# A change to a kernel

A Trainium2 kernel in Tile. Each change is traced through the code before it is run; then its result is given, and at the end why.

## The inputs

From the reference program:

~~~python
D_MODEL = 1024
BATCH = 1
SEQ = 256
DEPTH = 1
CONV_DIM = D_MODEL
CONV_KERNEL = 31
SSM_EXPAND = 2
SSM_DIM = SSM_EXPAND * D_MODEL
SSM_HEAD_DIM = 64
SSM_HEADS = SSM_DIM // SSM_HEAD_DIM
SSM_GROUPS = 4
SSM_STATE = 128
SSM_CONV = 4
SSM_CHUNK = 128
SSM_BC = 2 * SSM_GROUPS * SSM_STATE
FFN_DIM = 2816
FFN_CONV = 3
DN_ALPHA = (2 * DEPTH) ** 0.25
DN_BETA = (8 * DEPTH) ** -0.25
LN_EPS = 1e-5
RMS_EPS = 1e-5
IN_SIZES = (2 * CONV_DIM, SSM_DIM, SSM_DIM + SSM_BC, SSM_HEADS, D_MODEL, D_MODEL)
IN_DIM = sum(IN_SIZES)
MOBA_HEADS = 8
MOBA_HEAD_DIM = 64
MOBA_BLOCK = 256
MOBA_TOPK = 3
MOBA_Q_CHUNK = 64
DIFF_HEADS = 4
DIFF_HEAD_DIM = 64
ATTN_Q_BLOCK = 128
ROPE_THETA = 10000.0
N_GROUPS = 4
EXPERTS_PER_GROUP = 8
N_EXPERTS = N_GROUPS * EXPERTS_PER_GROUP
EXPERT_TOPK = 2
D_EXPERT = 512
NORM_EPS = 1e-6
NEG_INF = -1e30
MOBA_WIDTH = MOBA_HEADS * MOBA_HEAD_DIM
DIFF_QK_WIDTH = DIFF_HEADS * 2 * DIFF_HEAD_DIM
DIFF_V_WIDTH = DIFF_HEADS * 2 * DIFF_HEAD_DIM
def setup_inputs(seed=0):
    out = dict(first_inputs(seed))
    for name, value in second_inputs(seed + 1).items():
        if name != "x":
            out[name + "_2"] = value
    return out
def setup_inputs(seed=0):
    import zlib
    import numpy as np
    out = dict(_drawn_inputs(seed))
    spreads = {}
    factors = {'conv_dw_b': 6.866,
     'conv_ln_g': 5.606,
     'conv_ln_b': 8.0,
     'ssm_conv_b': 8.0,
     'ssm_d': 8.0,
     'ssm_norm_w': 3.841,
     'ffn_dw_b': 6.535,
     'b_ada_2': 2.769,
     'norm1_g_2': 8.0,
     'lambda_q1_2': 6.506,
     'lambda_k1_2': 5.391,
     'lambda_k2_2': 5.193,
     'diff_subln_g_2': 8.0,
     'norm2_g_2': 4.307,
     'b_group_2': 6.414,
     'b_expert_2': 8.0,
     'final_g_2': 2.947}
    for name, (base, spread) in spreads.items():
        noise = np.random.default_rng([zlib.crc32(name.encode()), seed]).standard_normal(out[name].shape)
        drawn = base * np.exp(spread * noise) if base else spread * noise
        out[name] = jnp.asarray(drawn.astype(out[name].dtype))
    for name, factor in factors.items():
        out[name] = (out[name] * factor).astype(out[name].dtype)
    return out
~~~

## The kernel

This version passes the check below. Parts that the changes do not touch are left out, as marked.

~~~python
import math
from contextlib import ExitStack
import numpy as np
import concourse.bass as bass
import concourse.tile as tile
from concourse import mybir
from concourse._compat import with_exitstack
from concourse.masks import make_identity
F32 = mybir.dt.float32
F32R = mybir.dt.float32r
BF16 = mybir.dt.bfloat16
U32 = mybir.dt.uint32
I32 = mybir.dt.int32
AF = mybir.ActivationFunctionType
ALU = mybir.AluOpType
AX = mybir.AxisListType
PSUM = bass.MemoryType.PSUM
P = 128
T = 256
D = 1024
KD = 8
NH = 32
NE = 32
CAP = 64
UNIT = 2048
HALF = 1024
HL = 4
RING, RINGX, RINGA, RINGC, RINGB = 5, 8, 2, 2, 2
FFN = 2816
CK = 31
LN_EPS = 1e-5
RMS_EPS = 1e-5
NORM_EPS = 1e-6
ALPHA = 2.0 ** 0.25
LAM_INIT = 0.8 - 0.6 * math.exp(-0.3 * 0)
NEG = -1e30
WARM = 25
GENERAL = 10
PMC = 6
def _units():
    u = []
    def chan(name, src, col, n, kt=8):
        step = min(n, UNIT // kt)
        for j in range(n // step):
            u.append((f"{name}{j}", src, 0, kt, col + step * j, step))
    def tok(name, src, col, kt):
        for k in range(0, kt, 4):
            u.append((f"{name}_{k // 4}", src, k, min(4, kt - k), col, 512))
    for j in range(4):
        chan(f"glu{j}a", "w_in", 256 * j, 256)
        chan(f"glu{j}g", "w_in", 1024 + 256 * j, 256)
    xb = 4096
    for g in range(4):
        u.append((f"bc{g}", "w_in", 0, 8, (xb + 2048 + 128 * g, xb + 2560 + 128 * g), 256))
        chan(f"xs{g}", "w_in", xb + 512 * g, 512)
        tok(f"z{g}", "w_in", 2048 + 512 * g, 8)
    chan("ga", "w_in", 7200, 1024)
    chan("gb", "w_in", 8224, 1024)
    chan("ws", "w_ssm_out", 0, 1024, 16)
    chan("wc", "w_conv_out", 0, 1024)
    for n in range(2):
        tok(f"wo{n}", "w_o", 512 * n, 8)
# ... lines 63 to 79 left out
OFFSET = {}
# ... lines 81 to 112 left out
def layout(inp):
# ... lines 114 to 121 left out
    ex = np.empty((NE, 3, 2, P, UNIT), np.float32)
    for i, n in enumerate(("w_gate_2", "w_up_2")):
        ex[:, i] = sq[n].reshape(NE, 2, 4, P, 512).transpose(0, 1, 3, 2, 4).reshape(NE, 2, P, UNIT)
    ex[:, 2] = sq["w_down_2"].reshape(NE, 4, P, 2, 512).transpose(0, 3, 2, 1, 4).reshape(NE, 2, P, UNIT)
    out["experts"] = ex.reshape(-1)
    for key, group in (("pp", PP), ("pp2", PP2)):
        cols = []
        for n, width in group:
            v = sq[n]
            if n in ("conv_dw_w", "ssm_conv_w", "ffn_dw_w"):
                v = v.reshape(v.shape[0], -1, P).transpose(2, 1, 0).reshape(P, width)
            else:
                v = v.reshape(width, P).T
            cols.append(v)
        out[key] = np.ascontiguousarray(np.concatenate(cols, axis=1))
    out["rs"] = np.concatenate([sq[n].reshape(-1) for n, _ in RS])[None]
    out["rows"] = np.stack([sq[n].reshape(-1) for n in ROWS])
    out["final_g"] = np.ascontiguousarray(sq["final_g_2"].reshape(8, P).T)
    inv = (1.0 / (np.float32(10000.0) ** (np.arange(0, 64, 2, dtype=np.float32) / np.float32(64)))).astype(np.float32)
    ang = np.arange(T, dtype=np.float32)[:, None] * inv[None, :]
    c, s = np.cos(ang).astype(np.float32), np.sin(ang).astype(np.float32)
    out["rope"] = np.concatenate([c, c, -s, s], axis=1)
    return out
class Act:
# ... lines 146 to 156 stand in the diff
    V, S, G, PE = nc.vector, nc.scalar, nc.gpsimd, nc.tensor
    const = ctx.enter_context(tc.tile_pool(name="const", bufs=1, reuse_waits="tile"))
    ring = ctx.enter_context(tc.tile_pool(name="ring", bufs=RING, reuse_waits="tile"))
    tmp = ctx.enter_context(tc.tile_pool(name="tmp", bufs=2, reuse_waits="tile"))
    mm = ctx.enter_context(tc.tile_pool(name="mm", bufs=4, space=PSUM))
    sm = ctx.enter_context(tc.tile_pool(name="sm", bufs=2, space=PSUM))
    ss = ctx.enter_context(tc.tile_pool(name="ss", bufs=2, space=PSUM))
    ehl = ctx.enter_context(ExitStack())
    hl = ehl.enter_context(tc.tile_pool(name="hl", bufs=HL, reuse_waits="tile"))
    dense = ctx.enter_context(ExitStack())
    dcon = dense.enter_context(tc.tile_pool(name="dcon", bufs=1, reuse_waits="tile"))
    def after(ins):
        return tc.issue_after(ins) if ins is not None else ExitStack()
    def bank(pool, name):
        return pool.tile([P, 512], F32, tag="b", name=name)
    def stream(name):
        if name in ready:
            return ready[name][0], name
        off, kt, n = OFFSET[name]
        w = ring.tile([P, UNIT], F32, tag="w", name=f"w_{name}")
        src = I["stream"][off:off + P * kt * n].rearrange("(p m) -> p m", p=P)
        nc.sync.dma_start(w[:, :kt * n], src)
# ... lines 179 to 182 left out
    res = const.tile([P, 2, D], F32, name="res")
# ... lines 184 to 195 left out
    def row(name, pool):
        r = pool.tile([P, D], F32, tag="row", name=f"r_{name}", bufs=2)
        i = ROWS.index(name)
        nc.sync.dma_start(r, I["rows"][i:i + 1, :].to_broadcast([P, D]))
        return r
    def rsqrt(out, in_, scale, eps):
        n = out.free_size()
        first = V.tensor_scalar(out, in_, scale, eps, op0=ALU.mult, op1=ALU.add).ins
# ... lines 204 to 208 left out
    def mode_of(name):
        return modes.get(name, 3)
    sg_pool = dense.enter_context(tc.tile_pool(name="sg", bufs=2, reuse_waits="tile"))
    ada_pool = sg_pool
    def split(h, l, f):
        a = S.activation(h, f, AF.Copy)
        return a.ins, V.tensor_tensor(l, f, h.bitcast(F32), op=ALU.subtract).ins
    def split_act(a, kt, step=4):
        for k in range(0, kt, step):
            s = slice(k, min(kt, k + step))
# ... lines 219 to 221 left out
    def passes(w, name):
        if name in ready:
            return ready.pop(name)[1]
# ... lines 225 to 234 left out
        for i, (ks, cs) in enumerate(cuts):
# ... lines 236 to 238 left out
            got.append((ks, cs, [("h", h), ("l", h), ("h", l)]))
# ... lines 240 to 247 left out
    def gemm_chan(names, x, pool=mm, between={}):
        c, banks, put, last = 0, [], None, None
        for name in names:
            w, _ = stream(name)
            ps_ = passes(w, name)
            for i in range(w.shape[2] // P):
                if c % 2 == 0:
                    banks.append(bank(pool, f"ps_{name}_{i}").rearrange("p (c t) -> p c t", c=2))
                o = banks[-1][:, c % 2, :]
                if c in between:
                    with after(last):
# ... lines 259 to 261 left out
                for j, (k, part, wp) in enumerate(m):
                    with after(put):
                        last = PE.matmul(o, wp, getattr(x, part)[:, k, :],
                                         start=(j == 0), stop=(j == len(m) - 1)).ins
        return banks
    def gemm_tok(name, x, ktot, pool=mm, early=0):
# ... lines 268 to 274 left out
        for u in range(0, ktot, 4):
            w, nm = stream(f"{name}_{u // 4}")
            us.append((u, w.shape[1], passes(w, nm)))
# ... lines 278 to 286 left out
    def to_chan(src, evac, name, kt=8):
        for k in range(0, kt, 2):
            b = bank(sm, f"tr_{name}_{k}").rearrange("p (c t) -> p c t", c=2)
            for c in range(2):
                for t in range(2):
                    m = PE.transpose(b[:, c, t * P:(t + 1) * P], src(t, k + c), ident).ins
            evac(k, b)
        return m
    def affine_split(a, scale, bias, name):
        def evac(k, ps_):
            f = a.f[:, k:k + 2] if a.f is not None else sg_pool.tile([P, 2, T], F32, tag="sg", name=f"f_{name}{k}")
            for c in range(2):
                if k % 4:
                    a.last = V.tensor_scalar(f[:, c, :], ps_[:, c, :], scale(k + c), bias(k + c), op0=ALU.mult, op1=ALU.add).ins
                else:
                    a.act = S.activation(f[:, c, :], ps_[:, c, :], AF.Identity, scale=scale(k + c), bias=bias(k + c)).ins
# ... lines 303 to 306 left out
    def mean_rstd(x, name, eps=LN_EPS):
# ... lines 308 to 313 left out
        rstd.append(rsqrt(r, mv[:, 1:2], 1.0, eps))
        return mv[:, 0:1], r
    def norm_rows(xn, src, t, name, kind, eps=LN_EPS):
        x = src[:, t, :]
# ... lines 318 to 327 left out
        rstd.append(rsqrt(r, s2, 1.0 / D, NORM_EPS))
# ... lines 329 to 331 left out
    def affine_rows(dst, src, g, b, eng):
        for t in range(2):
            eng.tensor_tensor(dst[:, t, :], src[:, t, :], g, op=ALU.mult)
            eng.tensor_tensor(dst[:, t, :], dst[:, t, :], b, op=ALU.add)
    def chan4(x, t, k, name):
        b = bank(sm, f"tr_{name}_{t}{k}").rearrange("p (c t) -> p c t", c=4)
        for c in range(4):
            last = PE.transpose(b[:, c, :], x[:, t, (k + c) * P:(k + c + 1) * P], ident).ins
        return b, last
    def to_chan_split(x, a, scale, bias, name, banks, after):
        for t in range(2):
            tok = slice(t * P, (t + 1) * P)
            for k in range(0, 8, 4):
                b = banks[k // 4][0] if t == 0 else chan4(x, t, k, name)[0]
                f = a.f[:, k:k + 4, tok]
                for c in range(4):
                    if (k == 0) == (t == 0):
                        V.tensor_scalar(f[:, c, :], b[:, c, :], scale(k + c), bias(k + c), op0=ALU.mult, op1=ALU.add)
                    else:
                        with tc.issue_after(after):
                            S.activation(f[:, c, :], b[:, c, :], AF.Identity, scale=scale(k + c), bias=bias(k + c))
                a.act, a.last = split(a.h[:, k:k + 4, tok], a.l[:, k:k + 4, tok], f)
    def scale_bias(dst, src, scale, bias):
        S.activation(dst, src, AF.Identity, scale=scale, bias=bias)
# ... lines 356 to 360 left out
    def load_ada(n, w):
        for i, v in enumerate(w):
            off = OFFSET[f"ada{n}_{i}"][0]
            nc.sync.dma_start(v, I["stream"][off:off + P * UNIT].rearrange("(p m) -> p m", p=P))
            ready[f"ada{n}_{i}"] = (v.rearrange("p (k n) -> p k n", k=4), None)
    pending = []
    def step(n=1):
        for _ in range(n):
            pending.pop(0)()
# ... lines 370 to 374 left out
    def ada(n, pool=mm):
# ... lines 376 to 381 left out
        def evac():
            got.append(ada_pool.tile([P, 512], F32, tag="ada", name=f"sb_ada{n}", bufs=1))
            S.activation(got[0], ps_, AF.Copy)
        pending.append(evac)
        pending.append(lambda: total(n, got[0]))
    def ada_v(n):
        a = ada_pool.tile([P, 512], F32, tag="adv", name=f"sb_ada{n}", bufs=1)
        for i in range(2):
            w, _ = stream(f"ada{n}_{i}")
            for q in range(4):
                c = silu_c[:, 4 * i + q:4 * i + q + 1]
                if i + q:
                    V.scalar_tensor_tensor(a, w[:, q, :], c, a, op0=ALU.mult, op1=ALU.add)
                else:
                    V.tensor_scalar(a, w[:, q, :], c, None, op0=ALU.mult)
        return lambda: total(n, a)
    def mod_rows(col, pool, name):
        got = []
        for h in range(2):
            b = bank(pool, f"mr_{name}{h}")
            for c in range(4):
                PE.matmul(b[:, c * P:(c + 1) * P], col[:, 4 * h + c:4 * h + c + 1].to_broadcast([P, P]), ident,
# ... lines 404 to 417 stand in the diff
            w = rings[which].tile([P, UNIT], F32, tag="w", name=f"we_{e}_{i}")
            off = (6 * e + i) * P * UNIT
            src = I["experts"][off:off + P * UNIT].rearrange("(p m) -> p m", p=P)
            step_ = UNIT // 4 if e == NE - 1 and i > 2 else UNIT
# ... lines 422 to 428 stand in the diff
        hT = act(b1, 8, "hT")
        vpad = b1.tile([P, 8, T + CK - 1], F32, tag="vpad", name="vpad")
        cacc = b1.tile([P, 8, T], F32, tag="cacc", name="cacc")
        b1.tile([P, 8], F32, name="line1")
        ynT = Act(b1.tile([P, 16, T], F32, tag="ynT", name="ynT"))
        gate = {n: b1.tile([P, 8, T], F32, name=f"gate_{n}") for n in ("ga", "gb")}
        acs = b1.tile([P, T], BF16, name="acs")
        nacs = b1.tile([P, 2, 32], F32, name="nacs")
        dt = b1.tile([P, 2, 32], F32, name="dt")
        a_ = b1.tile([P, 2, 32], F32, name="a_")
        dec = b1.tile([P, 2, 32], F32, name="dec")
        with tc.tile_pool(name="pre", bufs=1, reuse_waits="tile") as pre:
            w_dt = pre.tile([P, 8, 32], F32, name="w_dt")
            x_sb = pre.tile([P, 2, D], F32, name="x_sb")
            nc.sync.dma_start(x_sb[:, 0, :], I["x"][0:P, :])
            nc.sync.dma_start(x_sb[:, 1, :], I["x"][P:T, :])
            nc.sync.dma_start(pp, I["pp"])
            xn0 = pre.tile([P, 2, D], F32, name="xn0")
            hT.f = pre.tile([P, 8, T], F32, name="hTf")
            for t in range(2):
                norm_rows(xn0, x_sb, t, "in", "ln")
# ... lines 450 to 473 left out
                slots = const.tile([P, CAP], F32, name="slots")
# ... lines 475 to 479 left out
            for j in range(4):
                with after(evacs[0] if j == 0 else None), after(evacs[1] if j == 0 else None):
# ... lines 482 to 485 left out
                if j == 1:
                    nc.sync.dma_start(w_dt, I["w_dt"])
                    nc.sync.dma_start(rs, I["rs"].to_broadcast([P, NRS]))
                    nc.sync.dma_start(pp2, I["pp2"])
# ... lines 490 to 536 left out
            rest = pre.tile([P, T], F32, name="rest")
            V.tensor_copy(acs[:96], pcs[:96, :T])
            for i in (1, 2):
                q = [slice(32 * j, 32 * j + 32) for j in range(i, 3)]
                for r in q:
                    V.tensor_tensor(rest[r], pcs[r, :T] if i == 1 else rest[r], acs[r], op=ALU.subtract)
                for r in q:
                    V.tensor_copy(acs[r], rest[r])
# ... lines 545 to 557 left out
        with tc.tile_pool(name="grp", bufs=1, reuse_waits="tile") as grp:
# ... lines 559 to 573 left out
            def ssd_core(g):
                bcT, xsT, zs = ssd.pop(g)
                h8 = slice(8 * g, 8 * g + 8)
# ... lines 577 to 600 left out
                for c in range(2):
                    tok = slice(c * P, (c + 1) * P)
# ... lines 603 to 607 left out
                    for q in range(2):
# ... lines 609 to 618 left out
                        ems.append(em)
# ... lines 620 to 658 left out
        rw = erw.enter_context(tc.tile_pool(name="rw", bufs=1, reuse_waits="tile", side="right"))
        late = e1.enter_context(tc.tile_pool(name="late", bufs=1, reuse_waits="tile"))
# ... lines 661 to 678 left out
        both = [P, 2, T]
# ... lines 680 to 684 left out
        for i in range(0, 8, 2):
            V.scalar_tensor_tensor(cacc[:, i:i + 2, :], b[:, None, :T].to_broadcast(both), -1.0 / D, cacc[:, i:i + 2, :],
# ... lines 687 to 694 left out
        rsqrt(crs, b[:, 0:2], 1.0 / D, LN_EPS)
# ... lines 696 to 698 left out
        rrow = b[:, None, :T].to_broadcast(both)
# ... lines 700 to 707 left out
        for n, i in ((4, "h"), (5, "l")):
            w = late.tile([P, 2, UNIT], F32, tag=f"ynT_{i}", name=f"w_ada{n}")
# ... lines 710 to 728 left out
    with ExitStack() as e2:
        b2 = e2.enter_context(tc.tile_pool(name="b2", bufs=1, reuse_waits="tile"))
        xn1 = b2.tile([P, 2, D], F32, tag="xn1", name="xn1")
# ... lines 732 to 736 left out
        with tc.issue_after(first.ins), tc.issue_after(h1T.last):
# ... lines 738 to 740 left out
        w_ada = [b2.tile([P, UNIT], F32, name=f"w_ada{i}") for i in range(3)]
# ... lines 742 to 745 left out
        for j in range(11):
# ... lines 747 to 750 left out
            if j == 2:
# ... lines 752 to 755 left out
                load_ada(7, (w_ada[2], b2.tile([P, UNIT], F32, tag="xn1", name="w_ada3")))
            cv = []
            for b, ps_ in enumerate(banks):
# ... lines 759 to 765 left out
                cv.append(o)
# ... lines 767 to 769 left out
        load_ada(8, [b2.tile([P, UNIT], F32, tag=i, name=f"w_ada8{i}") for i in ("ah", "al")])
# ... lines 771 to 779 left out
        xr = ring.tile([P, UNIT], F32, tag="w", name="xr").rearrange("p (t c) -> p t c", t=2)
        for t in range(2):
# ... lines 782 to 786 left out
            squared = norm_rows(xr, res, t, "n1", "rms")[1].ins
            if t == 0:
                u0 = [chan4(xr, t, k, "u") for k in (0, 4)]
# ... lines 790 to 793 left out
    with ExitStack() as e3:
        dense.close()
        b3o = e3.enter_context(tc.tile_pool(name="b3o", bufs=1, reuse_waits="tile"))
        for t in ("km", "vm", "qm", "kd"):
            b3o.tile([P, 4, T], F32, tag=t, name=f"{t}_")
        sg_pool = e3.enter_context(tc.tile_pool(name="sg2", bufs=2, reuse_waits="tile"))
        ec = e3.enter_context(ExitStack())
        dcon = ec.enter_context(tc.tile_pool(name="dcon2", bufs=1, reuse_waits="tile"))
# ... lines 802 to 808 left out
        eo = e3.enter_context(ExitStack())
        b3 = eo.enter_context(tc.tile_pool(name="b3", bufs=1, reuse_waits="tile"))
        eu = eo.enter_context(ExitStack())
        erw.close()
        rings["ringx"] = ctx.enter_context(tc.tile_pool(name="ringx", bufs=RINGX, reuse_waits="tile", side="right"))
        b3u = eu.enter_context(tc.tile_pool(name="b3u", bufs=1, reuse_waits="tile", side="right"))
        uT = act(b3u, 8, "uT", f=b3.tile([P, 8, T], F32, tag="gate_gm", name="uTf"))
        b3u.tile([P, 16], F32, name="line3")
        nc.sync.dma_start(rope, I["rope"].rearrange("(t p) c -> p t c", p=P))
        ob = RSO["b_group_2"]
        nc.sync.dma_start(rs, I["rs"][:, ob:ob + 36].to_broadcast([P, 36]))
        nc.sync.dma_start(w_rt, I["w_route"])
        to_chan_split(xr, uT, lambda k: s1[:, k:k + 1], lambda k: mod[:, k:k + 1], "u", u0, squared)
# ... lines 822 to 828 left out
        att = eu.enter_context(tc.tile_pool(name="att", bufs=1, reuse_waits="tile"))
        erot = eu.enter_context(ExitStack())
        rot = erot.enter_context(tc.tile_pool(name="rot", bufs=1, reuse_waits="tile"))
# ... lines 832 to 854 left out
        def softmax_parts(qT, kT, i, name):
# ... lines 856 to 858 left out
            for h in range(2):
                with after(m):
                    m = PE.matmul(banks[h][:, :3 * P], ident_b, mask_b.rearrange("p a b -> p (a b)"), start=True, stop=False).ins
            for q, k, b in ((slice(0, P), slice(0, P), slice(0, P)), (slice(P, T), slice(0, T), slice(P, 3 * P))):
                for h in range(2):
                    r = slice(64 * h, 64 * h + 64)
                    with after(m):
                        m = PE.matmul(banks[h][:, b], qT[r, i, q], kT[r, i, k], start=False, stop=(b.start > 0)).ins
            for h in range(2):
# ... lines 868 to 876 left out
                got.append((pr, sm_))
# ... lines 878 to 885 left out
        halves = (slice(0, P), slice(P, 384))
        def gates(n):
            for j in range(4):
                (ps_,) = gemm_chan([f"{n}{j}"], uT)
                S.activation(gate2[n][:, 2 * j:2 * j + 2, :], ps_, AF.Tanh, scale=0.5)
                if n == "gm" or j < 2:
                    prefetch(1)
# ... lines 893 to 908 left out
        prefetch(2)
        erot.close()
        sof = eu.enter_context(tc.tile_pool(name="sof", bufs=1, reuse_waits="tile"))
        omT = act(b3o, 4, "omT", tags=("km", "vm"), f=qmT)
        for i in range(4):
            parts = softmax_parts(qmT, kmT, i, "m")
            pts = []
            for h, (pr, r) in enumerate(parts):
                for q in range(2):
                    V.tensor_scalar(pr[:, halves[q]], pr[:, halves[q]], r[:, q:q + 1], None, op0=ALU.mult)
                pts.append(transposed(pr, f"m{i}{h}"))
            po = bank(ss, f"om{i}")
            m = None
            for t in range(2):
                for h in (1, 0):
                    c = slice(128 * i + 64 * h, 128 * i + 64 * h + 64)
                    with after(m):
                        m = PE.matmul(po[64 * h:64 * h + 64, t * P:T], vm[:, t, c], pts[h][:, t * T:T + t * P], start=(t == 0), stop=(t == 1)).ins
# ... lines 927 to 933 left out
        for i in range(4):
# ... lines 935 to 942 left out
            c = slice(128 * i, 128 * i + 128)
# ... lines 944 to 959 left out
        eu.close()
# ... lines 961 to 963 left out
        moe = ctx.enter_context(tc.tile_pool(name="moe", bufs=1, reuse_waits="tile", side="right"))
        rings["ringa"] = ctx.enter_context(tc.tile_pool(name="ringa", bufs=RINGA, reuse_waits="tile", side="right"))
        def osb(name):
            return moe.tile([P, 2, 512], F32, tag="osb", name=name)
        def small(name, shape, dt=F32):
            return moe.tile([P, *shape], dt, name=name)
# ... lines 970 to 976 left out
        g1 = osb("g1")
        g2 = moe.tile([P, 2, 512], F32, name="g2")
        for h, b in enumerate(mod_rows(mod[:, 16:24], sm, "g1")):
            S.activation(g1[:, h], b, AF.Copy)
        s2 = moe.tile([P, 8], F32, name="s2")
        V.tensor_scalar(s2, mod[:, 32:40], 1.0, None, op0=ALU.add)
        V.tensor_tensor(s2, s2, par("norm2_g_2", 0, 8), op=ALU.mult)
        rq = moe.tile([P, 2, 4], F32, name="rq")
        wr = moe.tile([P, 8, 36], F32, name="wr")
        V.tensor_tensor(wr, w_rt, s2[:, :, None].to_broadcast([P, 8, 36]), op=ALU.mult)
        shs = moe.tile([P, 36], F32, name="shs")
# ... lines 988 to 992 left out
        lgb = moe.tile([P, 36], F32, name="lgb")
        V.tensor_tensor(lgb, shw[:, :36], rs, op=ALU.add)
        prefetch(RINGA)
        mgT = Act(None, *(Halves(*(b3o.tile([P, 4, T], F32R, tag=t, name=f"mgT_{t}") for t in tags))
                          for tags in (("km", "qm"), ("vm", "kd"))))
        for j, ps_ in enumerate(gemm_chan(units("pd", 2), odT)):
# ... lines 999 to 1001 left out
            h, l = (x.parts[j // 2][:, 2 * (j % 2):2 * (j % 2) + 2] for x in (mgT.h, mgT.l))
            S.activation(h, gm, AF.Copy, scale=0.5)
            V.scalar_tensor_tensor(l, gm, 0.5, h.bitcast(F32), op0=ALU.mult, op1=ALU.subtract)
        eo.close()
        ec.close()
        rings["ringc"] = ctx.enter_context(tc.tile_pool(name="ringc", bufs=RINGC, reuse_waits="tile", side="right"))
        rt = e3.enter_context(tc.tile_pool(name="rt", bufs=1, reuse_waits="tile"))
        flat = g2.rearrange("p a b -> p (a b)")
        used = [0]
        def temp(name, shape, dt=F32):
# ... lines 1012 to 1017 left out
            return x if len(shape) == 1 else x.rearrange("p (%s) -> p %s" % (("a b", "a b") if len(shape) == 2 else ("a b c", "a b c")), **dict(zip("abc", shape)))
        squares = moe.tile([P, 1024], F32, tag="obl", name="squares")
# ... lines 1020 to 1025 left out
        def rows(t, c0, n, part, ps_, order_=None):
            c = slice(c0, c0 + n)
# ... lines 1028 to 1030 left out
            with after(order_):
                S.activation(squares[:, c], res[:, t, c], AF.Square, scale=D ** -0.5, accum_out=rq[:, t, part:part + 1])
        def turned(t, k0, n, eng):
            b = bank((sm, ss)[t], f"tr_x2_{t}{k0}")
            for k in range(n):
                m = PE.transpose(b[:, k * P:(k + 1) * P], res[:, t, (k0 + k) * P:(k0 + k + 1) * P], ident).ins
# ... lines 1037 to 1039 left out
            else:
                copies.append(S.activation(x, b[:, :n * P], AF.Copy).ins)
            return m
        def logits(t, k0, n):
            for k in range(k0, k0 + n):
                m = PE.matmul(plg[t][:, :36], xT[t][:, k * P:(k + 1) * P], wr[:, k, :], start=(k == 0), stop=(k == 7)).ins
# ... lines 1046 to 1053 left out
        def factor(t, parts):
            r = r2[:, t:t + 1]
            if parts > 2:
# ... lines 1057 to 1059 left out
        def choose(t):
# ... lines 1061 to 1071 left out
            found.append((gm, em, ep, oh1))
            return V.scalar_tensor_tensor(selb[:, t], slots[:, :32], ep[:, 0:1], oh1, op0=ALU.is_equal, op1=ALU.add).ins
        def number(t):
            m = PE.matmul(ppos[:, 32 * t:32 * t + 32], before_b, selb[:, t], start=True, stop=(t == 0)).ins
            if t:
                m = PE.matmul(ppos[:, 32:64], ones_b, selb[:, 0], start=False, stop=True).ins
# ... lines 1078 to 1087 left out
        def wu1(b, part):
# ... lines 1089 to 1093 left out
            return i.ins
        def after_all(m, *steps):
            for f, *a in steps:
                with after(m):
                    m = f(*a)
            return m
        m = after_all(None, (wu1, 0, 0), (turned, 0, 0, 4, S), (wu1, 1, 0), (wu1, 2, 0), (turned, 1, 0, 4, S),
                      (wu1, 0, 1), (logits, 0, 0, 4), (wu1, 1, 1), (wu1, 2, 1), (logits, 1, 0, 4),
                      (wu1, 0, 2), (wu1, 0, 3))
        rows(0, 512, 512, 1, pw[0][0])
        factor(0, 2)
        m = after_all(m, (wu1, 1, 2), (wu1, 1, 3), (wu1, 2, 2), (turned, 0, 4, 4, S))
        rows(1, 512, 256, 1, pw[1][0][:, :256], copies[-1])
        m = after_all(m, (wu1, 2, 3))
        rows(1, 768, 256, 2, pw[2][0][:, :256])
        m = after_all(m, (logits, 0, 4, 4), (turned, 1, 4, 2, S), (turned, 1, 6, 2, S), (logits, 1, 4, 2))
        chosen = choose(0)
        ppos = bank(sm, "ppos")
        factor(1, 3)
        m = after_all(m, (logits, 1, 6, 2))
        with after(chosen):
            choose(1)
        prefetch(RINGC + 1)
    ehl.close()
# ... lines 1118 to 1123 stand in the diff
        for h in range(2):
            for i, x in enumerate(parts):
                for t in range(2):
                    for k in range(4):
                        m = PE.matmul(xb[h][:, k * P:(k + 1) * P], x(t, 4 * h + k), oh[:, t].rearrange("p e c -> p (e c)"),
                                      start=(i == t == k == 0), stop=(i == len(parts) - 1 and t == 1 and k == 3)).ins
        return xb, m
    def place(dst, p, t, w=None):
        for e in range(2):
            q = slice(2 * p + e, 2 * p + e + 1)
            if w:
                i = V.tensor_scalar(dst[:, t, e], far, pos[:, t, q], w(q), op0=ALU.is_equal, op1=ALU.mult)
            else:
                i = V.tensor_scalar(dst[:, t, e], far, pos[:, t, q], None, op0=ALU.is_equal)
        return i.ins
    spreads = []
    def spread(p, xb):
        xg = moe2.tile([P, 8, P], F32, tag="xg", name=f"xg{p}")
        for k in range(8):
            src = xb[k // 4][:, (k % 4) * P:(k % 4 + 1) * P]
            if k < 4:
                scale_bias(xg[:, k, :], src, s2[:, k:k + 1], mod[:, 24 + k:25 + k])
            else:
                spreads.append(V.tensor_scalar(xg[:, k, :], src, s2[:, k:k + 1], mod[:, 24 + k:25 + k], op0=ALU.mult, op1=ALU.add).ins)
        return xg
    oh0 = moe2.tile([P, 2, 2, CAP], F32, tag="ow", name="oh0")
    xb0 = [bank(ss, f"xg0{h}") for h in range(2)]
    acc = [[bank(mm, f"acc{t}{h}") for h in range(2)] for t in range(2)]
    def residual(t, h):
        return PE.matmul(acc[t][h], ident, res[:, t, h * 512:(h + 1) * 512], start=True, stop=False).ins
    def first_gather(t, h):
        for k in range(4):
            m = PE.matmul(xb0[h][:, k * P:(k + 1) * P], res[:, t, (4 * h + k) * P:(4 * h + k + 1) * P],
                          oh0[:, t].rearrange("p e c -> p (e c)"), start=(t == k == 0), stop=(t == 1 and k == 3)).ins
# ... lines 1158 to 1162 left out
    first = after_all(m, (residual, 1, 1), (first_gather, 0, 1), (first_gather, 1, 0), (first_gather, 1, 1))
    def weights():
        for t, (gm, em, ep, oh1) in enumerate(found):
            ng, gs, w, gx = temp(f"ng{t}", [2]), temp(f"gs{t}", [1]), temp(f"w{t}", [2]), temp(f"gx{t}", [4])
            oh0_ = temp(f"oh0{t}", [32])
            V.tensor_scalar(oh0_, slots[:, :32], ep[:, 0:1], None, op0=ALU.is_equal)
            V.tensor_scalar(ng[:, 0:1], gm[:, 0:1], -1.0, None, op0=ALU.mult)
            V.tensor_scalar(ng[:, 1:2], em[:, 0:1], -1.0, None, op0=ALU.mult)
            S.activation(gx, lgg[:, t, 0:4], AF.Exp, bias=ng[:, 0:1], accum_out=gs)
            S.activation(w[:, 1:2], em[:, 1:2], AF.Exp, bias=ng[:, 1:2])
            V.tensor_scalar(w[:, 0:1], w[:, 1:2], 1.0, gs, op0=ALU.add, op1=ALU.mult)
            V.reciprocal(w[:, 0:1], w[:, 0:1])
            V.tensor_tensor(w[:, 1:2], w[:, 1:2], w[:, 0:1], op=ALU.mult)
            V.tensor_scalar(wte[:, t], oh0_, w[:, 0:1], None, op0=ALU.mult)
            V.scalar_tensor_tensor(wte[:, t], oh1, w[:, 1:2], wte[:, t], op0=ALU.mult, op1=ALU.add)
        PE.matmul(ppos[:, 64:96], ones_b, selb[:, 0], start=True, stop=False)
        PE.matmul(ppos[:, 64:96], ones_b, selb[:, 1], start=False, stop=True)
        cmax = temp("cmax", [1])
        V.tensor_reduce(cmax, ppos[:, 64:96], axis=AX.X, op=ALU.max)
        V.tensor_copy(cmax_i, cmax)
        V.scalar_tensor_tensor(wover, pos, CAP - 1024.0, wte, op0=ALU.is_ge, op1=ALU.mult)
# ... lines 1184 to 1194 stand in the diff
    def every_expert():
# ... lines 1196 to 1202 stand in the diff
            for c in range(2):
                for t in range(2):
                    PE.transpose(b[:, c, t * P:(t + 1) * P], xr[:, t, (k + c) * P:(k + c + 1) * P], ident)
                scale_bias(hT2[:, k + c, :], b[:, c, :], s2[:, k + c:k + c + 1], mod[:, 24 + k + c:25 + k + c])
        over = ring.tile([P, UNIT], F32, tag="w", name="over")
        hd, ob, dg = over[:, :512], over[:, 1024:1536], over[:, 1536:1536 + P]
        hdT = over[:, 512:1024].rearrange("p (f c) -> p f c", f=4)
        ecount = moe.tile([P, 1], F32, name="ecount")
        V.memset(ecount, 0.0)
        with tc.For_i(0, NE, 1) as e:
            msk = over[:, 1664:1664 + 2 * NE].rearrange("p (t e) -> p t e", t=2)
            wcol = moe.tile([P, 2], F32, name="wcol")
            V.tensor_scalar(msk, slots[:, None, :NE].to_broadcast([P, 2, NE]), ecount, None, op0=ALU.is_equal)
            V.tensor_tensor(msk, msk, wover, op=ALU.mult)
            V.tensor_reduce(wcol, msk, axis=AX.X, op=ALU.add)
            V.tensor_scalar(ecount, ecount, 1.0, None, op0=ALU.add)
            def unit(i, t):
                u = ring.tile([P, UNIT], F32, tag="w", name=f"wo_{i}{t}")
                nc.sync.dma_start(u, I["experts"][bass.ds(e * (6 * P * UNIT) + i * (P * UNIT), P * UNIT)].rearrange("(p m) -> p m", p=P))
                return u.rearrange("p (k n) -> p k n", k=4)
            for t in range(2):
                pgu = [bank(sm, f"og{t}{i}") for i in range(2)]
                for i in range(4):
                    u = unit(i, t)
                    for k in range(4):
                        PE.matmul(pgu[i // 2], hT2[:, 4 * (i % 2) + k, t * P:(t + 1) * P], u[:, k, :],
                                  start=(i % 2 == 0 and k == 0), stop=(i % 2 == 1 and k == 3))
                S.activation(hd, pgu[0], AF.Silu)
                V.tensor_tensor(hd, hd, pgu[1], op=ALU.mult)
                b = bank(ss, f"oht{t}")
                for f in range(4):
                    PE.transpose(b[:, f * P:(f + 1) * P], hd[:, f * P:(f + 1) * P], ident)
                S.activation(hdT, b.rearrange("p (f c) -> p f c", f=4), AF.Copy)
                V.tensor_scalar(dg, ident, wcol[:, t:t + 1], None, op0=ALU.mult)
                for h in range(2):
                    u = unit(4 + h, t)
                    pd = bank(sm, f"opd{t}{h}")
                    for f in range(4):
                        PE.matmul(pd, hdT[:, f, :], u[:, f, :], start=(f == 0), stop=(f == 3))
                    V.tensor_tensor(ob, pd, g2[:, h, :], op=ALU.mult)
                    PE.matmul(acc[t][h], dg, ob, start=False, stop=False)
    def g2_rows():
# ... lines 1245 to 1256 stand in the diff
            for t in range(2):
                b = (half[t][:, :D], half[t][:, D:], part3[:, t])[i]
                S.activation(b, rest[t], AF.Copy)
                if i < 2:
                    V.tensor_tensor(rest[t], rest[t], b, op=ALU.subtract)
    waiting = None
    done = None
    def add_up(cm, obs, hs=(0, 1), stop=False):
        for h in hs:
            for i, o in enumerate(obs):
# ... lines 1267 to 1277 stand in the diff
            for i in loads:
                read.enter_context(after(i.ins))
        ow = moe2.tile([P, 2, 2, CAP], F32, tag="ow", name=f"ow{p}")
        for t in range(2):
            place(ow, p, t, lambda q: wte[:, t, q])
        owf = ow.rearrange("p t e c -> p t (e c)")
        pgu = [bank(sm, f"pg{p}"), bank(sm, f"pu{p}")]
        def gate_up(j):
            for i in (2 * j, 2 * j + 1):
                for k in range(4):
                    for e in range(2):
                        m = PE.matmul(pgu[j][64 * e:64 * e + 64, :], xg[:, 4 * (i % 2) + k, 64 * e:64 * e + 64], w[i][e][:, k, :],
                                      start=(i % 2 == 0 and k == 0), stop=(i % 2 == 1 and k == 3))
            return m.ins
        def places():
# ... lines 1293 to 1307 stand in the diff
            with after(m):
# ... lines 1309 to 1316 stand in the diff
        with after(m):
            if waiting and not last:
                m = add_up(*waiting)
        with after(m):
            b = bank(ss, f"ht{p}")
            hdT = hdt(f"hdT{p}")
            for f in range(4):
                m = PE.transpose(b[:, f * P:(f + 1) * P], hd[:, f * P:(f + 1) * P], ident).ins
                if last and f % 2:
                    c = slice(f - 1, f + 1)
                    S.activation(hdT[:, c], b.rearrange("p (f c) -> p f c", f=4)[:, c], AF.Copy)
            if not last:
                S.activation(hdT, b.rearrange("p (f c) -> p f c", f=4), AF.Copy)
        if not last:
            oh = moe2.tile([P, 2, 2, CAP], BF16, tag="oh", name=f"oh{p + 1}")
            for t in range(2):
                with after(placed if p == 0 else None):
                    place(oh, p + 1, t)
            with after(m):
                xb, m = gather(p + 1, oh, parts)
                xg = spread(p + 1, xb)
        if not last:
            with after(m):
                wpl, cm, m = places()
# ... lines 1341 to 1350 stand in the diff
        obs = [moe.tile([P, 2, 512], F32R, tag=t, name=f"{t}{p}") for t in ("osb", "obl")]
        halves2 = [slice(0, T), slice(T, 2 * T)]
        if last:
            o1 = ring.tile([P, 512], F32, tag="w", name="o1")
        def down(h):
            pd = bank(sm, f"pd{p}{h}")
            for f in range(4):
                for e in range(2):
                    m = PE.matmul(pd[64 * e:64 * e + 64, :], hdT[:, f, 64 * e:64 * e + 64], w[4 + h][e][:, f, :],
                                  start=(f == 0), stop=(f == 3))
            o = o1 if last and h else hid(f"ob{p}{h}")
            for c in halves2 if last and h else (slice(0, 512),):
                V.scalar_tensor_tensor(o[:, c], pd[:, c], wpl, g2[:, h, c], op0=ALU.mult, op1=ALU.mult)
            if not (last and h):
                split(obs[0][:, h, :], obs[1][:, h, :], o)
            return m.ins
        with after(m):
            done = down(0)
        with after(done):
            done = down(1)
        if last:
            with after(done):
                done = add_up(cm, obs, (0,), True)
            with after(done):
                for t in range(2):
                    for j in range(2):
                        c = slice(j * T, (j + 1) * T)
                        PE.matmul(acc[t][1][:, c], cm.bitcast(F32)[:, t * P:(t + 1) * P], o1[:, c], start=False, stop=(j == 1))
        else:
# ... lines 1380 to 1386 stand in the diff
    for t in range(2):
        S.activation(y[:, t, :512], acc[t][0], AF.Square, scale=D ** -0.5, accum_out=q[:, t, 0:1])
        V.tensor_scalar(q[:, t, 0:1], q[:, t, 0:1], NORM_EPS, None, op0=ALU.add)
        V.tensor_tensor(yg[:, t, 0], acc[t][0], fgr[:, 0], op=ALU.mult)
    rr = [moe.tile([P, 1], F32, name=f"fr{t}") for t in range(2)]
    sums = []
    for t, r in enumerate(rr):
        squared = S.activation(y[:, t, 512:], acc[t][1], AF.Square, scale=D ** -0.5, accum_out=q[:, t, 1:2]).ins
        sums.append(V.tensor_tensor(r, q[:, t, 0:1], q[:, t, 1:2], op=ALU.add).ins)
        G.tensor_tensor(r, r, neghalf[:, 0:1], op=ALU.pow)
    for t, r in enumerate(rr):
        with after(squared), after(sums[-1]):
            S.activation(y[:, t, :512], yg[:, t, 0], AF.Copy, scale=r)
            nc.sync.dma_start(out[t * P:(t + 1) * P, :512], y[:, t, :512])
            V.scalar_tensor_tensor(y[:, t, 512:], acc[t][1], r, fgr[:, 1], op0=ALU.mult, op1=ALU.mult)
            nc.sync.dma_start(out[t * P:(t + 1) * P, 512:], y[:, t, 512:])
WSJ = 1
MODES = {n: 4 for n in ("ws0", "ws1", "ws2", "ws3", "wo1_1", "dn1_5", "qm_1", "glu0a0")}
def kernel(**inputs):
    import concourse.bacc as bacc
    from concourse.bass_utils import run_bass_kernel_spmd as run
    arrays = {f"in_{k}": v for k, v in layout(inputs).items()}
    nc = bacc.Bacc("TRN2", target_bir_lowering=False, num_devices=1, dynamic_dma_scratch_size=256)
    I = {k[3:]: nc.dram_tensor(k, v.shape, mybir.dt.from_np(v.dtype), kind="ExternalInput").ap() for k, v in arrays.items()}
    o = nc.dram_tensor("out_0", (T, D), F32, kind="ExternalOutput").ap()
    with tile.TileContext(nc) as tc:
        block_kernel(tc, I, o, MODES)
    r = run(nc, [arrays], core_ids=[0])
    return r.results[0]["out_0"].reshape(1, T, D)
~~~

## The check

Each version is built for the chip and then run in the instruction-level simulator with its race detector on. The run must end, and the outputs must be finite and agree with the reference within bounds. A version can fail by a data race, a semaphore race, a deadlock, NaN or inf, wrong values, a read of memory that it has not written, or a refusal by the build. The simulator fills memory that was never written with NaN and refuses most reads of bytes that still belong to an earlier tile. Tile gives a tile its slot at its first write; tiles of one tag take their slots in the order in which the code first writes them, while other ready work may be reordered; a deadlock over slots is found when the kernel is built.

## Change 1, to the kernel above

~~~diff
--- before.py
+++ after.py
@@ -146,11 +146,11 @@
     def __init__(self, f=None, h=None, l=None):
         self.f, self.h, self.l = f, h, l
 class Halves:
-    def __init__(self, *parts):
-        self.parts = parts
+    def __init__(self, *parts, n=4):
+        self.parts, self.n = parts, n
     def __getitem__(self, i):
         p, k, *r = i
-        return self.parts[k // 4][(p, k % 4, *r)]
+        return self.parts[k // self.n][(p, k % self.n, *r)]
 @with_exitstack
 def block_kernel(ctx, tc, I, out, modes):
     nc = tc.nc
@@ -404,14 +404,16 @@
                           start=True, stop=True)
             got.append(b)
         return got
-    fetched, rings = [], {"ring": ring}
+    fetched, rings = {}, {"ring": ring}
+    LAID = (4, 5)
+    queue = [c for c in range(6 * NE) if c not in LAID]
     slots_ = (["ringx"] * RINGX + ["ringa"] * RINGA + ["ring"] + ["ringc"] * RINGC + ["ring"] * (RING - 1) + ["ringb"] * RINGB
               + ["ringe"] + ["ringd"] * RINGB + ["ringe"])
     asked = [None]
     def prefetch(n):
-        while n > 0 and len(fetched) < 6 * NE:
+        while n > 0 and queue:
             n -= 1
-            c = len(fetched)
+            c = queue.pop(0)
             e, i = 2 * (c // 12) + c % 2, (c % 12) // 2
             which = slots_.pop(next(j for j, r in enumerate(slots_) if c < 6 * NE - 12 or r != "ring"))
             slots_.append(which)
@@ -422,7 +424,7 @@
             for j in range(0, UNIT, step_):
                 with after(asked[0]):
                     asked[0] = nc.sync.dma_start(w[:, j:j + step_], src[:, j:j + step_]).ins
-            fetched.append(w.rearrange("p (k n) -> p k n", k=4))
+            fetched[c] = w.rearrange("p (k n) -> p k n", k=4)
     erw = ctx.enter_context(ExitStack())
     with ExitStack() as e1:
         b1 = e1.enter_context(tc.tile_pool(name="b1", bufs=1, reuse_waits="tile"))
@@ -1118,6 +1120,18 @@
     rings.update((n, ctx.enter_context(tc.tile_pool(name=n, bufs=RINGB, reuse_waits="tile"))) for n in ("ringb", "ringd", "ringe"))
     prefetch(RING - 1 + 3 * RINGB)
     moe2 = ctx.enter_context(tc.tile_pool(name="moe2", bufs=1, reuse_waits="tile"))
+    eov = ctx.enter_context(ExitStack())
+    ov = eov.enter_context(tc.tile_pool(name="ov", bufs=1, reuse_waits="tile"))
+    def laid():
+        u = [ov.tile([P, 4, 512], F32, name="ov0"), Halves(*(moe.tile([P, 2, 512], F32, tag=t, name=f"ov_{t}") for t in ("osb", "obl")), n=2)]
+        for c, x in zip(LAID, u):
+            off = (6 * (c % 2) + c // 2) * P * UNIT
+            src = I["experts"][off:off + P * UNIT].rearrange("(p k n) -> p k n", p=P, k=4)
+            for t, k in ((x, slice(0, 4)),) if c == LAID[0] else zip(x.parts, (slice(0, 2), slice(2, 4))):
+                with after(asked[0]):
+                    asked[0] = nc.sync.dma_start(t, src[:, k]).ins
+            fetched[c] = x
+    laid()
     def gather(p, oh, parts):
         xb = [bank(ss, f"xg{p}{h}") for h in range(2)]
         m = None
@@ -1184,11 +1198,11 @@
     xg = spread(0, xb0)
     with after(spreads[-1]):
         weights()
-    mo3 = ctx.enter_context(tc.tile_pool(name="mo3", bufs=1, reuse_waits="tile"))
+    later = {}
     def hid(name):
-        return mo3.tile([P, 512], F32, tag="hid", name=name)
+        return later["mo3"].tile([P, 512], F32, tag="hid", name=name)
     def hdt(name):
-        return mo3.tile([P, 4, P], F32, tag="hdT", name=name)
+        return later["mo3"].tile([P, 4, P], F32, tag="hdT", name=name)
     def past_capacity():
         with tc.If(full > CAP):
             every_expert()
@@ -1196,7 +1210,7 @@
         xr = ring.tile([P, 2, D], F32, tag="w", name="xr2")
         for t in range(2):
             V.tensor_tensor(xr[:, t], half[t][:, :D], half[t][:, D:], op=ALU.add)
-            V.tensor_tensor(xr[:, t], xr[:, t], part3[:, t], op=ALU.add)
+            V.tensor_tensor(xr[:, t], xr[:, t], later["part3"][:, t], op=ALU.add)
         hT2 = ring.tile([P, 8, T], F32, tag="w", name="hT2")
         for k in range(0, 8, 2):
             b = bank(ss, f"tr_h2_{k}").rearrange("p (c t) -> p c t", c=2)
@@ -1245,12 +1259,12 @@
         for h, b in enumerate(mod_rows(mod[:, 40:48], sm, "g2")):
             S.activation(g2[:, h], b, AF.Copy)
     half = [res[:, t, :].bitcast(BF16) for t in range(2)]
-    part3 = mo3.tile([P, 2, D], BF16, tag="part3", name="part3")
     parts = [lambda t, k: half[t][:, k * P:(k + 1) * P], lambda t, k: half[t][:, D + k * P:D + (k + 1) * P],
-             lambda t, k: part3[:, t, k * P:(k + 1) * P]]
+             lambda t, k: later["part3"][:, t, k * P:(k + 1) * P]]
     def split_rows():
-        rest = [osb("rest0").rearrange("p a b -> p (a b)"),
-                moe.tile([P, 2, 512], F32, tag="obl", name="rest1").rearrange("p a b -> p (a b)")]
+        both = rings["ringx"].tile([P, 2, D], F32, tag="w", name="rest")
+        rest = [both[:, t] for t in range(2)]
+        part3 = later["part3"]
         for t in range(2):
             V.tensor_scalar(rest[t], res[:, t], r2[:, t:t + 1], None, op0=ALU.mult)
         for i in range(3):
@@ -1267,11 +1281,9 @@
                 for t in range(2):
                     m = PE.matmul(acc[t][h], cm[:, t * P:(t + 1) * P], o[:, h, :], start=False, stop=stop and i == 1)
         return m.ins
-    with after(spreads[3]):
-        split_rows()
     for p in range(NE // 2):
         last = p == NE // 2 - 1
-        w = [fetched[12 * p + 2 * i:12 * p + 2 * i + 2] for i in range(6)]
+        w = [[fetched[12 * p + 2 * i + e] for e in range(2)] for i in range(6)]
         if p == GENERAL:
             loads, (full,) = nc.values_load_multi_w_load_instructions(cmax_i[0:1, 0:1], min_val=0, max_val=T)
             read = ctx.enter_context(ExitStack())
@@ -1293,15 +1305,23 @@
             b = bank(ss, f"cm{p}")
             for t in range(2):
                 m = PE.transpose(b[:, t * P:(t + 1) * P], owf[:, t, :], ident).ins
-            wpl = mo3.tile([P, 1], F32, tag="wpl", name=f"wpl{p}")
+            wpl = later["mo3"].tile([P, 1], F32, tag="wpl", name=f"wpl{p}")
             V.tensor_reduce(wpl, b[:, :T], axis=AX.X, op=ALU.add)
-            cm = mo3.tile([P, T], F32R, tag="cm", name=f"cm{p}")
+            cm = later["mo3"].tile([P, T], F32R, tag="cm", name=f"cm{p}")
             V.tensor_scalar(cm, b[:, :T], 0.0, None, op0=ALU.not_equal)
             return wpl, cm, m
         with after(done or first):
             m = gate_up(0)
         if p == GENERAL:
             read.close()
+        if p == 0:
+            with after(m):
+                m = gate_up(1)
+            eov.close()
+            later["mo3"] = ctx.enter_context(tc.tile_pool(name="mo3", bufs=1, reuse_waits="tile"))
+            later["part3"] = later["mo3"].tile([P, 2, D], BF16, tag="part3", name="part3")
+            with after(spreads[3]):
+                split_rows()
         hd = hid(f"hid{p}")
         S.activation(hd, pgu[0], AF.Silu)
         if last:
@@ -1309,8 +1329,9 @@
                 m = add_up(*waiting)
             with after(m):
                 wpl, cm, m = places()
-        with after(m):
-            m = gate_up(1)
+        if p:
+            with after(m):
+                m = gate_up(1)
         for j in range(2):
             c = slice(j * T, (j + 1) * T)
             V.tensor_tensor(hd[:, c], hd[:, c], pgu[1][:, c], op=ALU.mult)
@@ -1341,10 +1362,10 @@
         if p == 0:
             with after(m):
                 g2_rows()
-            fgc = mo3.tile([P, 8], F32, name="fgc")
+            fgc = later["mo3"].tile([P, 8], F32, name="fgc")
             nc.sync.dma_start(fgc, I["final_g"])
         if p == NE // 2 - 2:
-            fgr = mo3.tile([P, 2, 512], F32, tag="part3", name="fgr")
+            fgr = later["mo3"].tile([P, 2, 512], F32, tag="part3", name="fgr")
             with after(m):
                 for h, b in enumerate(mod_rows(fgc, sm, "fg")):
                     S.activation(fgr[:, h], b, AF.Copy)
@@ -1380,7 +1401,7 @@
             waiting = (cm, obs)
         if p == GENERAL:
             past_capacity()
-        prefetch(12)
+        prefetch(12 if p else 12 - len(LAID))
     y = ring.tile([P, 2, D], F32, tag="w", name="y")
     yg = ring.tile([P, 2, 2, 512], F32, tag="w", name="yg")
     q = moe.tile([P, 2, 2], F32, name="fq")
~~~

### Trace

1. The hunks in order.
- `Halves` takes `n`, default 4.
- `fetched` becomes a dict; `queue` leaves out `LAID = (4, 5)`, 190 entries; `prefetch` pops `c` from it.
- `fetched[c] = ...`.
- New pool `ov` with `ov0` [P,4,512] F32; `ov_osb`, `ov_obl` on `moe` tags `osb`, `obl`; three sync DMAs in `laid()`.
- `mo3` opens later, reached through `later`.
- `every_expert` reads `later["part3"]`.
- `part3` moves; `rest` takes a `ringx` slot, tag `w`, [P,2,D] F32.
- `split_rows()` leaves its place before the loop; `w` is built from the dict.
- `wpl`, `cm` via `later`; at p == 0 come `gate_up(1)`, `eov.close()`, `mo3`, `part3`, `split_rows()`.
- `if p:` guards the old `gate_up(1)`.
- `fgc`, `fgr` via `later`.
- The closing `prefetch` asks 10 at p == 0.

2. Do the laid units carry the right bytes? `prefetch` maps c = 4 to `e = 0, i = 2` and c = 5 to `e = 1, i = 2`, with `off = (6 * e + i) * P * UNIT`, units 2 and 8. `laid()` forms `6 * (c % 2) + c // 2`: 0 + 2 = 2 and 6 + 2 = 8. `"(p k n) -> p k n"` with k = 4 gives n = 512, equal to the two-stage view in `prefetch`. For c = 5, `src[:, 0:2]` and `src[:, 2:4]` fill the two [P,2,512] parts, F32 to F32 on the sync queue, no cast. `w[2][1][:, k, :]` goes through `__getitem__`: k = 0, 1 read `parts[0][:, 0]`, `[:, 1]`; k = 2, 3 read `parts[1]` likewise. `mgT` keeps n = 4. The mapping agrees.

3. When are the laid tiles read and freed? Only `gate_up(1)` at p = 0 reads them, with i = 2. Their slots were last held by `g1` (`osb`) and `squares` (`obl`), both used in the routing phase; the DMAs wait on those releases and nothing in routing waits on the DMAs, since `after(asked[0])` only chains later DMAs behind them. The next `osb`/`obl` tiles are `obs` at p = 0, first written in `down(0)` after `gate_up(1)`. `rest0` and `rest1` have left those tags. No cycle on these two tags.

4. Names and space. `hid`, `places`, `parts[2]`, `fgc` and `every_expert` are all first called after `later["mo3"]` and `later["part3"]` are set at p = 0; `first_gather` reads `res`. `ov` opens after `moe2` and closes before `mo3` opens, in stack order. `ov` takes 4 × 512 × 4 = 8192 bytes. `mo3` takes `hid` 2048, `hdT` 2048, `cm` 1024, `part3` 4096 and small tiles, above 9216, and the two are not open together. `both` is 2 × 1024 × 4 = 8192 bytes, the size of a `w` slot.

5. How many units are fetched before the loop? `slots_` has 8 + 2 + 1 + 2 + 4 + 2 + 1 + 2 + 1 = 23 entries. The printed calls add up to 4 (`gm`) + 2 (other gate, j < 2) + 2 + 2 + 3 + 10 = 23, matching the list. The two calls of `gates` are left out, but the assignment of rings follows `slots_` whatever the call sites. Queue positions: `ringx` gets c = 0–3, 6–9; `ringa` 10, 11; `ring` 12; `ringc` 13, 14; `ring` 15–18; `ringb` 19, 20; `ringe` 21; `ringd` 22, 23; `ringe` 24. All eight `ringx` slots are held when the loop starts.

6. Is every key present at trace time? Trip 0 needs 0–11, present. After trip 0, 33 queue entries plus the two laid give c ≤ 34; trip 1 needs ≤ 23. After trip p the highest is 34 + 12p, and trip p + 1 needs 12p + 23. Middle trip 7 ends at 118, trip 8 needs 107. After trip 13 it is 190, and trip 14 pops 191, the last, before trip 15 reads it. No lookup misses.

7. Can `both` get a `ringx` slot? It is the ninth tile of tag `w` there, first written by `V.tensor_scalar(rest[t], res[:, t], r2...)`. c = 0–3 are read only by `gate_up(0)` at p = 0 (i = 0, 1), which needs `xg` from `spread(0, xb0)` and not `split_rows`. So a slot frees. `after(spreads[3])` names an instruction of that same `spread`, already done. In code order `both` precedes the units of `prefetch(10)`. VectorE work coded after it (`hd` multiply) follows `gate_up(0)` anyway, and `place(ow, ...)` for p = 0 is coded before it. The suspicion closes on `m = gate_up(0)`.

8. Steady state of the rings with the extra tenant. `prefetch(10)` gives `ringx` c = 25–32 and `ringa` 33, 34. `ringx` holders 0–3, 6, 7 free in the two `gate_up`, 8 and 9 in `down(0)`, `both` at the end of `split_rows`: all within trip 0, none needing c ≥ 25. `ringa` 10, 11 free in `down(1)`. After that unit c reuses the slot of c − 23, an earlier consumer: 35 after 12, 47 after 24, 48 after 25. In the tail, positions 23–189 cycle until c = 180 (position 178, offset 178 mod 23 = 17, `ringb`). The non-`ring` slots then run `ringb`×2, `ringe`, `ringd`×2, `ringe`, `ringx`×6 for 180–191, replacing c = 157–168, all consumed by trip 14's first `gate_up`. The chain of `asked[0]` runs in consumption order apart from 4 and 5, issued after 24; units up to 24 take fresh slots or `ring` slots of earlier phases, so they do not wait on trip 0.

9. Do `ring` slots suffice for `every_expert` at p = 10? It takes `xr2`, `hT2`, `over` and units, at least four at once, before `prefetch(12)` of trip 10. Fetched so far: c ≤ 34 + 108 = 142. `ring` offsets are 10 and 13–16, and position is c − 2. Position 125 (offset 10) is c = 127; positions 128–131 are c = 130–133; the next, 148, is not yet asked. c = 127, 130, 131 belong to trip 10 and are released. c = 132, 133 belong to trip 11 (132–143) and are read only after the `If`. That leaves 3 free slots of `RING` = 5.

10. Compare with the passing code, where position equals c: `ring` holds 125, 128–131, all in trip 10, so five slots are free at `GENERAL = 10`. The shift by two moves two of them into trip 11. Inside the `If`: `xr2` takes one slot, `hT2` a second, `over` a third. `xr2` is released after the transposes, giving one slot for `unit(i, t)`. So step 9's "four at once" overstates it: three suffice if releases happen inside the block. `over` is first written in the loop (`msk`), after `xr2`'s readers. Then `hT2`, `over` and one unit live together; each unit is read by four matmuls that need no later unit, so the units pass one by one through one slot. No cycle forms, only lost overlap.

11. The moved `split_rows` overwrites `res` through `half`. `residual` and `first_gather` read `res` earlier in code, and `gather(1, ...)` reads `parts` later, so the tracked accesses order them. `pgu[0]` and `pgu[1]` are the two `sm` banks, both started before the Silu, in separate banks; `g2_rows` asks for `sm` later in the code.

12. Weighing. Indices, names, space and tag orders close. The tightest place is `ring` inside `past_capacity`, down to three free slots; it closes because `xr` is last read by `PE.transpose(b[:, c, ...], xr[...])` before the first `unit`. The next riskiest access, `both` in a full `ringx`, closes on `gate_up(0)`. A slot deadlock at build remains the residual risk; the forecast is a pass.

Verdict before the run: it passes the check (chance of passing: 62 in 100).

### Result

The version deadlocked.

~~~text
DeadlockException: Deadlock detected!
Tile ow12_10557 (needed by I-10558, InstTensorScalarPtr from kernel.py::1149) is waiting for a slot of tag 'ow' of pool 'moe2' (bufs=1); all of that tag's slots are held by ow11_10376.
Tile oh13_10615 (needed by I-10616, InstTensorScalarPtr from kernel.py::1151) is waiting for a slot of tag 'oh' of pool 'moe2' (bufs=1); all of that tag's slots are held by oh12_10434.
Tile xr2_10192 (needed by I-10191, BassTileConditionalBlock from kernel.py::1207) is waiting for a slot of tag 'w' of pool 'ring' (bufs=5); only 2 of that tag's slots are held (by we_22_0_9998, we_23_0_10000), but this control-flow block can't start until as many are free as its body uses.
If the tiles on a line above must be live at the same time, raise bufs= for their tag or give some of them another tag.
  line 1433, in kernel: with tile.TileContext(nc) as tc:
~~~

## Trying a fix

Steps 9 and 10 counted we_22_0 and we_23_0 (c 132, 133) in ring, yet passed xr2's block with three slots; here it must have all five free to start. LAID skips two turns of slots_, setting this off. The repair restores those turns; ow12 and oh13 wait behind.

~~~diff
--- before.py
+++ after.py
@@ -1132,4 +1132,5 @@
                     asked[0] = nc.sync.dma_start(t, src[:, k]).ins
             fetched[c] = x
+            slots_.append(slots_.pop(0))
     laid()
     def gather(p, oh, parts):
~~~

From c = 25 on, every unit takes the pool it had in the passing kernel. At p = 10, with c up to 142 fetched, ring holds 125 and 128–131, all read by then. The new risk lies in early reuse: c = 33 follows 12 and 36–39 follow 15–18, each read a trip before it is needed; ringx carries both plus 25–30, seven tiles for eight slots. A pass is likely. Chance of passing: 87 in 100.

The patched version passed the check.

The check passes: the block of `past_capacity` now gets its slots. That no tight place remains at other values of `GENERAL` is not shown, and the patched version was not run on a chip. This cures the fault for the check and keeps the change whole; two `ringx` turns are passed over. The same rotation by two turns could stand after `laid()`. "each read a trip before it is needed" holds for c = 33; 15–18 are read in trip 1, 36–39 in trip 3.

## Why change 1 failed

The builder's message gives the rule that decides the case: this control-flow block starts only when the `ring` slots that its body uses are free together, so releases inside it do not help it to start. Before the change each unit took one turn of the cycle, which put every `ring` tenant at that point in trip 10 itself, with its reads coded before the `If`. With the change, `we_22_0` and `we_23_0` are read only by `gate_up(0)` of trip 11, coded after the block, while the block waits for their slots.

On a chip. The build stops while the instructions are being ordered, so no program exists and nothing reaches a chip.

The trace in hindsight. Step 9 found the two holders correctly: "c = 132, 133 belong to trip 11 ... That leaves 3 free slots". Step 10 then dismissed them: "three suffice if releases happen inside the block". It assumed that a conditional block takes slots one at a time, as straight-line code does, and that `xr2`'s slot is recycled inside it.

The trace itself pointed the other way: step 10 noted that in the passing kernel all five `ring` slots are free at `GENERAL = 10`, and that the shift by two broke this. Yet it concluded "No cycle forms, only lost overlap", and step 12 closed on the reuse of `xr2`'s slot inside the block. The patched version brings the five free slots back and passes.

Step 7's "needs `xg` from `spread(0, xb0)`", the counts of steps 5 and 6 and the holders in step 9 hold.

To carry over. When a change alters which tiles hold a pool's slots, recount which tiles of a tag are still held at each control-flow block, such as a `tc.If`, whose body uses that tag. A holder read only after the block counts against the slots the block needs free at entry; releases inside the body do not help it to start.
